# A change to a kernel

A Trainium2 kernel in raw Bass. Each change is traced through the code before it is run; then its result is given, and at the end why.

## The inputs

From the reference program:

~~~python
D_MODEL = 1024
BATCH = 1
SEQ = 256
DEPTH = 1
N_MEM = 256
D_MIX = D_MODEL
D_MLSTM = D_MIX // 2
N_MLSTM_HEADS = 4
MLSTM_HEAD_DIM = D_MLSTM // N_MLSTM_HEADS
MLSTM_CHUNK = 128
CONV_WIDTH = 5
D_GMLP = D_MIX - D_MLSTM
N_GMLP_GROUPS = 4
GMLP_GROUP_DIM = D_GMLP // N_GMLP_GROUPS
GMLP_CHUNK = 128
N_GATES = 4 * N_MLSTM_HEADS
PROJ_COLS = 4 * D_MLSTM + N_GATES + 2 * D_GMLP
N_XATTN_HEADS = 4
XATTN_HEAD_DIM = D_MODEL // N_XATTN_HEADS
N_EXPERT_GROUPS = 4
EXPERTS_PER_GROUP = 8
N_EXPERTS = N_EXPERT_GROUPS * EXPERTS_PER_GROUP
TOP_K_IN_GROUP = 2
D_EXPERT = D_MODEL // 2
MOE_BLOCK = 128
RMS_EPS = 1e-6
LN_EPS = 1e-5
NEG_INIT = -1e30
DEPTH_2 = 2
N_BRANCHES = 3
NORM_EPS = 1e-6
D_HYENA = 512
HYENA_EMB_DIM = 33
HYENA_FILTER_ORDER = 64
HYENA_FAST_DECAY_PCT = 0.3
HYENA_SLOW_DECAY_PCT = 1.5
HYENA_DECAY_TARGET = 1e-2
GLA_HEADS = 4
GLA_KEY_DIM = 512
GLA_VALUE_DIM = 512
GLA_HEAD_K = GLA_KEY_DIM // GLA_HEADS
GLA_HEAD_V = GLA_VALUE_DIM // GLA_HEADS
GLA_CHUNK = 64
def setup_inputs(seed=0):
    out = dict(first_inputs(seed))
    for name, value in second_inputs(seed + 1).items():
        if name != "x":
            out[name + "_2"] = value
    return out
def setup_inputs(seed=0):
    import zlib
    import numpy as np
    out = dict(_drawn_inputs(seed))
    spreads = {}
    factors = {'conv_b': 4.993, 'b_rg': 8.0, 'ln_v_b': 5.698}
    for name, (base, spread) in spreads.items():
        noise = np.random.default_rng([zlib.crc32(name.encode()), seed]).standard_normal(out[name].shape)
        drawn = base * np.exp(spread * noise) if base else spread * noise
        out[name] = jnp.asarray(drawn.astype(out[name].dtype))
    for name, factor in factors.items():
        out[name] = (out[name] * factor).astype(out[name].dtype)
    return out
~~~

## The kernel

This version passes the check below. Parts that the changes do not touch are left out, as marked.

~~~python
import concourse.bass as bass
from concourse import mybir
import contextlib
import numpy as np
F32 = mybir.dt.float32
F32R = mybir.dt.float32r
BF16 = mybir.dt.bfloat16
I32 = mybir.dt.int32
ALU = mybir.AluOpType
ACT = mybir.ActivationFunctionType
AX = mybir.AxisListType
T = 256
# ... lines 13 to 16 left out
U_MOE = 33
GROUPS = 16
UNITS_PER_GROUP = 12
U_B2 = U_MOE + GROUPS * UNITS_PER_GROUP
# ... lines 21 to 27 left out
N_UNITS = U_B2 + (2 * L_CHUNKS + 1) // 2
# ... lines 29 to 48 left out
def constants():
    s = np.arange(128)[:, None]
    t = np.arange(128)[None, :]
    c = np.zeros((128, N_CON), np.float32)
    def put(name, a):
        c[:a.shape[0], CON[name]:CON[name] + a.shape[1]] = a
    put("ident", (s == t).astype(np.float32))
    put("ones", np.ones((128, 128), np.float32))
    put("le", (s <= t).astype(np.float32))
    put("ge", (s >= t).astype(np.float32))
    put("lt", (s < t).astype(np.float32))
    put("mf", np.where(s <= t, 0.0, NEG).astype(np.float32))
    put("mb", np.where(s >= t, 0.0, NEG).astype(np.float32))
    oh = np.zeros((4, 4, 128), np.float32)
# ... lines 63 to 65 left out
    put("iota", np.broadcast_to(np.arange(64, dtype=np.float32)[None], (128, 64)))
    le = (s <= t).astype(np.float32)
    cf = np.concatenate([le - le[:, 63:64], le[:, 63:64], 1.0 - le[:, 63:64]], axis=1)
    ge = (s >= t).astype(np.float32)
    cb = np.concatenate([ge - ge[:, 64:65], ge[:, 64:65], 1.0 - ge[:, 64:65]], axis=1)
    put("cf", cf.astype(np.float32))
    put("cb", cb.astype(np.float32))
    m1 = np.ones((128, 128), np.float32)
# ... lines 74 to 76 left out
    put("m2", np.concatenate([(s > t).astype(np.float32)[:64, :64]] * 2, axis=0))
    edge = np.ones((4, 16), np.float32)
# ... lines 79 to 83 left out
    put("lrone", ((s == 16) | (s == 48)).astype(np.float32))
    put("edge", np.broadcast_to(edge.reshape(1, 64), (128, 64)))
    return c
def dft_tables():
    s = np.arange(256, dtype=np.float64)[:, None]
    w = 2.0 * np.pi * (np.arange(256, dtype=np.float64)[None, :] + 0.5) / 512.0
    a = s * w
    out = np.zeros((128, 4, 2, 256), np.float32)
    out[:, 0] = np.cos(a).reshape(2, 128, 256).transpose(1, 0, 2)
    out[:, 1] = np.sin(a).reshape(2, 128, 256).transpose(1, 0, 2)
    out[:, 2] = (np.cos(a).T / 256.0).reshape(2, 128, 256).transpose(1, 0, 2)
    out[:, 3] = (np.sin(a).T / 256.0).reshape(2, 128, 256).transpose(1, 0, 2)
    return out.reshape(128, 2048)
def filter_tables():
    L = T
    t = np.linspace(0.0, 1.0, L, dtype=np.float32)[:, None]
    w = (2.0 * np.pi * np.arange(L, dtype=np.float32)[:, None] / L).astype(np.float32)
    f = np.linspace(1e-4, 15, 16, dtype=np.float32)[None, :]
    ang = (f * w).astype(np.float32)
    z = np.concatenate([t, np.cos(ang), -np.sin(ang)], axis=-1).astype(np.float32)
    mx, mn = np.log(1e-2) / 0.3, np.log(1e-2) / 1.5
    deltas = np.linspace(mn, mx, 512, dtype=np.float32)
    decay = np.exp(-t * np.abs(deltas)).astype(np.float32)
    return np.ascontiguousarray(z.T), np.ascontiguousarray(decay.reshape(2, 128, 512).transpose(1, 0, 2).reshape(128, 1024))
class Signal:
    def __init__(self, nc, name, step=1):
        self.sem, self.step, self.n, self.at, self.known = nc.alloc_semaphore(name), step, 0, {}, False
    def up(self, *event):
        self.n += self.step
        if event:
            assert self.at.setdefault(event, self.n) == self.n, (self.sem.name, event)
        return self.sem, self.step
# ... lines 116 to 121 left out
class Port:
    def __init__(self, engine=None):
        self.engine, self.met, self.chunk = engine, {}, 0
    def wait_ge(self, sem, value):
        if self.met.get(sem.name, 0) < value:
            self.met[sem.name] = value
            if self.engine:
                self.engine.wait_ge(sem, value)
    def then_inc(self, sem, step):
        return self
    def matmul(self, *a, **k):
        return self.engine.matmul(*a, **k) if self.engine else self
# ... lines 134 to 161 left out
    def dma_start(self, *a):
        return self.engine.dma_start(*a) if self.engine else self
# ... lines 164 to 180 left out
BASE = 16896
R = 7
NH = 6
LAHEAD = 4
CAP = 64
WARM = 12
B2 = 2 * U_B2
MAGIC = 1.5 * 2.0 ** 23
C1, C2 = 6.28125, float(np.float32(2 * np.pi - 6.28125))
C3 = float(np.float32(2 * np.pi - 6.28125 - np.float64(np.float32(C2))))
PI_LO = float(np.nextafter(np.float32(np.pi), np.float32(0)))
SC = 128 ** -0.5
XS = 256 ** -0.5
CON_WIDTH = {"iota": 64, "onehot": 512, "cf": 130, "cb": 130, "m2": 64, "edge": 64, "lrone": 1}
LOW_ON_POOL = {1, 3} | {B2 + l * L_CHUNKS + L_AT[n] + i for l, n, i in
                        ((0, "v", 0), (0, "v", 3), (0, "g", 0), (0, "g", 2),
# ... lines 197 to 205 stand in the diff
    home = {u: u % R for u in range(U_MOE)}
    home.update(FIRST_HOMES)
    follow, u = {}, max(FIRST_HOMES) + 1
    for v in range(U_MOE, U_B2):
        slot = home[v]
        if u < LAST_UNIT.get(slot, N_UNITS):
            home[u] = slot
            follow[v] = u
            u += 1
    assert u == U_B2 + R
    for u in range(u, N_UNITS):
        home[u] = home[u - R]
    return home, follow
class Region:
    def __init__(self, nc, start, end):
        self.nc, self.o, self.end = nc, start, end
    def __call__(self, name, shape, dt=F32, keep=True):
        n = 2 if dt == BF16 else 4
        for w in shape[1:]:
            n *= w
        t = self.nc.alloc_sbuf_tensor_at(name, shape, dt, offset=self.o)
        if keep:
            self.o += (n + 31) // 32 * 32
        assert self.o <= self.end, (name, self.o, self.end)
        return t
class Memory:
    def __init__(self, nc):
        def at(name, shape, off, dt=F32):
            return nc.alloc_sbuf_tensor_at(name, shape, dt, offset=off)
        fix = Region(nc, BASE, 229344)
# ... lines 236 to 238 left out
        LA_AT = fix.o
# ... lines 240 to 253 left out
        self.RING = fix("RING", [128, R, 2048], keep=False)
        self.RINGL = fix("RINGL", [128, R, 2048], F32R)
        Z, ZEND = fix.o, fix.end
        self.P = [nc.alloc_psum_tensor(f"P{i}", [128, 512], F32) for i in range(8)]
        z = Region(nc, Z, ZEND)
        self.KT = z("KT", [128, 8, 256])
        self.MEM = z("MEM", [128, 2, 1024], keep=False)
# ... lines 261 to 272 left out
        self.GV = z("GV", [128, 2, 512], keep=False)
# ... lines 274 to 289 left out
        WF_AT = Z + 34816
        WR_AT = WF_AT + 16384
        assert WR_AT + 8192 <= K1_AT - 8192
        z = Region(nc, Z, K1_AT - 8192)
        XT_AT = z.o
        self.XT = z("XT", [128, 2, 8, 256])
        self.ST = z("ST", [128, 2, 2, 256], F32R)
        GS_AT = z.o
        self.GS = z("GS", [128, 512])
        self.HT = z("HT", [128, 4, 128])
        self.YSH = z("YSH", [128, 1024], F32R)
        self.SS = z("SS", [128, 2, 256], F32R)
        self.SW = z("SW", [128, 2, 256])
        self.RS = z("RS", [128, 7, 64])
        self.MB = z("MB", [128, 2, 32], BF16)
        self.YSL = at("YSL", [128, 1024], CONS_AT + 4 * CON["le"], F32R)
        assert CON["le"] + 1024 <= CON["iota"]
        assert z.o <= WF_AT
# ... lines 308 to 320 stand in the diff
        self.WR = zr("WR", [128, 8, 40])
        self.WRH = zr("WRH", [128, 8, 40], F32R)
        self.WRL = zr("WRL", [128, 8, 40], F32R)
        self.LGT = zr("LGT", [40, 256])
        self.LG = zr("LG", [128, 2, 40])
        self.BRB = zr("BRB", [128, 40])
        self.BRD = zr("BRD", [40, 40])
        self.LTB = zr("LTB", [128, 128], BF16)
        self.ONB = zr("ONB", [128, 128], BF16)
        self.RXH = at("RXH", [128, 4, 256], Z + 16384, F32R)
        self.RXL = at("RXL", [128, 4, 256], Z + 28672, F32R)
        self.RUH = at("RUH", [128, 4, 256], Z, F32R)
        self.RUL = at("RUL", [128, 4, 256], Z + 4096, F32R)
        self.RT = at("RT", [128, 5, 80], Z + 16384)
        self.NHI = at("NHI", [128, 2, 1024], HB_AT, F32R)
        self.NLO = at("NLO", [128, 2, 1024], LB_AT, F32R)
        self.XN2 = at("XN2", [128, 2, 1024], WF_AT + 4096)
        self.H32 = at("H32", [128, 8, 256], XT_AT)
        self.WF = at("WF", [128, 4, 1024], WF_AT + 4096)
        assert WF_AT + 4096 + 16384 <= K1_AT - 8192
        self.GF = at("GF", [128, 2, 512], GS_AT)
# ... lines 342 to 350 stand in the diff
        self.GSB = b2("GSB", [128, 2, 512])
        self.X0 = b2("X0", [128, 4, 256])
        self.ZV = b2("ZV", [128, 4, 256])
        self.QPC = b2("QPC", [128, 2, 260])
        self.CVT = b2("CVT", [128, 2, 256])
        QT_AT = b2.o
        self.QT = b2("QT", [128, 4, 256])
        KT_AT = b2.o
        self.KTT = b2("KTT", [128, 4, 256])
        VV_AT = b2.o
        self.VV = b2("VV", [128, 2, 512])
        LAB_AT = b2.o
        self.LAB = b2("LAB", [128, 2, 2, 512])
        QE_AT = b2.o
        self.QE = b2("QE", [128, 2, 2, 130])
        self.KE = b2("KE", [128, 2, 2, 128])
# ... lines 367 to 374 left out
        self.PW = b2("PW", [128, 4, 128], keep=False)
# ... lines 376 to 391 left out
        assert SM_AT + 8192 <= K1_AT
# ... lines 393 to 407 left out
        for name, off in (("ek1", K1_AT), ("ef2", WF_AT + 8192), ("ef1", WF_AT), ("ewr", WR_AT), ("egs", Z + 20480),
                          ("ez", K1_AT - 8192), ("ext", Z + 8192), ("eha", HA_AT), ("ela", LA_AT), ("ew0", WH_AT),
                          ("ew1", WH_AT + 8192), ("ew2", WH_AT + 16384)):
# ... lines 411 to 445 left out
def spread(ap, *shape):
    return ap.unsqueeze(len(ap.shape)).broadcast_to(list(shape))
# ... lines 448 to 450 left out
class Signals:
    def __init__(self, nc):
        self.every = []
        def signal(name, step=1):
            self.every.append(Signal(nc, name, step))
            return self.every[-1]
        self.stream = signal("stream")
        self.unit = signal("unit")
        self.turned = signal("turned")
        self.turn = signal("turn")
        self.product = signal("product")
# ... lines 462 to 477 left out
        self.scale = signal("scale")
        self.norm_lo = signal("norm_lo")
        self.act_lo = signal("act_lo")
        self.drain = signal("drain")
        self.vec = signal("vec")
        self.conv = signal("conv")
        self.count = signal("count")
        self.resid = signal("resid")
        self.merged = signal("merged")
        self.gen_v = signal("gen_v")
        self.lo_p = signal("lo_p")
        self.cleared_p = signal("cleared_p")
        self.gained = signal("gained")
        self.pooled = signal("pooled")
        self.waved = signal("waved")
        self.landed = {name: signal(f"landed_{name}", 16) for name in (*range(R), *EXTRA)}
# ... lines 494 to 502 stand in the diff
        return self.lo_p if c in LOW_ON_POOL else self.lo
    def counted(self):
        for sig in self.every:
            sig.known, sig.total, sig.n = True, sig.n, 0
def fetch(e, m, s, A, u):
    e.dma_start(m.slot[m.home[u]], A["ws"][u]).then_inc(*s.landed[m.home[u]].up(u))
def hi_half(e, m, s, c):
    e.wait_ge(*s.landed[m.home[c // 2]][c // 2])
    if c >= B2 + NH or NH <= c < B2:
        e.wait_ge(*s.stream[c - NH])
    elif c >= B2:
        slot = f"ew{(c - B2) // 2}"
        e.wait_ge(*s.unit[max(u for u in range(U_MOE, U_B2) if m.home[u] == slot)])
    e.activation(m.hi(c), m.raw(c), ACT.Copy).then_inc(*s.hi.up(c))
def hi_halves(e, m, s, first, end):
# ... lines 518 to 526 left out
def square(e, m, s, x, column, scale, *event, width=512):
    n = s.square.n
    e.wait_ge(s.square.sem, n - 1)
    e.activation(m.JNK[:, n % 2 if n > 1 else 0, 0:width], x, ACT.Square, bias=0.0, scale=scale,
# ... lines 531 to 561 left out
def rstd_diagonal(e, m, s, tag, t, before=None):
# ... lines 563 to 883 left out
def scalar_mixer(e, m, s):
# ... lines 885 to 905 left out
    for kind in range(4):
        e.activation((m.IG if kind < 2 else m.FG)[:, kind % 2, :], m.P[m.bank[4]][32 * kind:32 * kind + 4, 0:256],
                     ACT.Identity, bias=m.par("gate_b", p=4, p0=32 * kind), scale=1.0).then_inc(*s.evac.up("gate", kind))
# ... lines 909 to 943 left out
    e.activation(rt, rt, ACT.Ln, bias=1.0).then_inc(*s.func.up("log f"))
# ... lines 945 to 953 left out
    for d in range(2):
        ta, tb = slice(d * 128, d * 128 + 128), slice((1 - d) * 128, (1 - d) * 128 + 128)
        e.activation(m.KWR[:, d, :], m.IG[:, d, ta], ACT.Exp, bias=at_end(m.NC[0:4, :, :], d, d)).then_inc(*s.func.up("kwr", d))
        e.activation(m.SI[:, d, :], m.NC[0:4, d, tb], ACT.Exp, bias=m.SM[0:4, 16 + d:17 + d]).then_inc(*s.func.up("si", d))
# ... lines 958 to 1043 left out
def scalar_conv_in(e, m, s, i):
# ... lines 1045 to 1050 left out
    e.activation(m.QK[:, i, :], bank[:, 0:256], ACT.Identity, bias=m.par("conv_b", i),
# ... lines 1052 to 1340 left out
def sync_attend(e, m, s, A):
# ... lines 1342 to 1345 left out
    e.dma_start(m.WR[:, :, :], A["wr"]).then_inc(*s.wr_in.up(0))
    for u in range(30, U_MOE):
# ... lines 1348 to 1374 left out
def tensor_attend(e, m, s):
# ... lines 1376 to 1380 left out
    b = m.next_bank("bias")
    e.wait_ge(*s.vec["bias diagonal"])
    for sig, event in m.free[b]:
        e.wait_ge(*sig[event])
    e.matmul(m.P[b][:, 0:40], m.con("ones", p=40), m.BRD[:, :], start=True, stop=True).then_inc(*s.product.up("bias"))
    m.free[b] = [(s.drain, ("bias",))]
# ... lines 1387 to 1489 left out
def scalar_att_exp(e, m, s, h):
# ... lines 1491 to 1494 left out
    for t in range(2):
        p = e.activation(m.PX[:, h % 2, t, :], m.P[4 + h % 2][:, t * 256:(t + 1) * 256], ACT.Exp, bias=sm[:, 2 + t:3 + t],
# ... lines 1497 to 1503 left out
def vector_attend(e, m, s):
# ... lines 1505 to 1507 left out
    e.tensor_scalar(m.BRD[:, :], m.con("ident", 0, 40, p=40), m.par("br", p=40), None,
                    ALU.mult).then_inc(*s.vec.up("bias diagonal"))
# ... lines 1510 to 1512 left out
    e.wait_ge(*s.product["bias"])
    e.tensor_copy(m.BRB[:, :], m.P[m.bank["bias"]][:, 0:40]).then_inc(*s.drain.up("bias"))
    lo_halves(e, m, s, 53, 55)
    for h in range(4):
        if h == 3:
            e.wait_ge(*s.wr_in[0])
# ... lines 1519 to 1615 left out
def tensor_route(e, m, s):
    b = m.next_bank("logits")
    assert b != 1
# ... lines 1619 to 1694 left out
def numbered(e, m, s, rest, tag):
    shape = list(rest.shape)
    io = m.con("iota", 0, shape[2]).unsqueeze(1).broadcast_to(shape)
# ... lines 1698 to 1702 left out
def one_hot(e, m, s, rest, index, hot, tag):
    shape = list(rest.shape)
    io = m.con("iota", 0, shape[2]).unsqueeze(1).broadcast_to(shape)
# ... lines 1706 to 1711 left out
def vector_route(e, m, s):
# ... lines 1713 to 1718 left out
    e.wait_ge(*s.drain["bias"])
# ... lines 1720 to 1766 left out
def vector_route_weights(e, m, s):
# ... lines 1768 to 1779 left out
    e.reciprocal(pt, pt).then_inc(*s.vec.up("group weight"))
    e.wait_ge(*s.func["expert exp"])
    e.tensor_scalar(w1, qd, 1.0, None, ALU.add).then_inc(*s.vec.up("w1 under"))
    e.wait_ge(*s.vec["w1 under"])
    e.reciprocal(w1, w1).then_inc(*s.vec.up("w1 over"))
    e.wait_ge(*s.vec["w1 over"])
    e.tensor_tensor(w1, w1, pt, ALU.mult).then_inc(*s.vec.up("w1"))
    e.wait_ge(*s.vec["w1"])
    e.tensor_tensor(w2, w1, qd, ALU.mult).then_inc(*s.vec.up("w2"))
    e.wait_ge(*s.vec["w2"])
    for t in range(2):
        e.tensor_scalar(weights[:, t, :], one[:, t, :], w1[:, t:t + 1], None, ALU.mult).then_inc(*s.vec.up("weight 1", t))
        e.wait_ge(*s.vec["weight 1", t])
        e.scalar_tensor_tensor(weights[:, t, :], two[:, t, :], w2[:, t:t + 1], weights[:, t, :], ALU.mult,
                               ALU.add).then_inc(*s.vec.up("weight", t))
    e.wait_ge(*s.vec["weight", 1])
# ... lines 1796 to 1802 stand in the diff
FILTER_SINE = ((6,), (14,), (), ())
def filter_steps(steps, g):
    n = g - FILTER_FIRST
    return [(n // 4, i) for i in steps[n % 4]] if 0 <= n < 8 else []
def gather_steps(g):
    G = g // 2 + 1
    return [(G, i) for i in ((4, 5) if g % 2 else (2, 3))] if G < GROUPS // 2 else []
def turn_steps(g):
    G = 0 if g == 0 else g // 2 + 1
    return [(G, 7), (G, 8)] if (g == 0 or g % 2) and G < GROUPS // 2 else []
ALL_PARTS = ((0, 0), (0, 1), (1, 0), (1, 1))
def combine_parts(g, late):
    if g == 0 or g == GROUPS - 1:
        return ()
    if g == GROUPS - 2:
        return ALL_PARTS[2:] if late else ALL_PARTS[:2]
    return ALL_PARTS if late else ()
def sync_experts(e, m, s, A):
    e.wait_ge(*s.product["places"])
    e.wait_ge(*s.vec["places"])
    fetch(e, m, s, A, 51)
    for v in range(U_MOE, U_B2):
        if v == first_unit(14):
            watch_count(e, m, s)
        if v == first_unit(15):
            sync_general(e, m, s, A)
# ... lines 1829 to 1852 stand in the diff
        if g == GROUPS - 2:
            watch_count(e, m, s)
        for which in range(2):
            for kp in range(4):
                tensor_products(e, m, s, g, which, kp)
        for G, step in gather_steps(g):
            tensor_prepare(e, m, s, G, step)
        for t, n in combine_parts(g, False):
            tensor_combine_part(e, m, s, g - 1, t, n)
        b = m.next_misc(("hidden", g))
        e.wait_ge(*s.drain["hidden", g])
        for sig, event in m.free[b]:
            e.wait_ge(*sig[event])
        for k in range(4):
            p = e.transpose(m.P[b][:, k * 128:(k + 1) * 128], m.GS[:, k * 128:(k + 1) * 128], m.con("ident"))
        p.then_inc(*s.turn.up("hidden", g))
# ... lines 1869 to 1927 left out
def tensor_products(e, m, s, g, which, kp):
    G, r, u = g // 2, (g // 2) % 2, first_unit(g) + 4 * which + kp
# ... lines 1930 to 1940 left out
    p.then_inc(*s.unit.up(u))
    if kp == 3:
        m.free[which] = [(s.drain, ("hidden", g))] if which else [(s.evac, ("silu", g))]
def tensor_down(e, m, s, g, k):
    u = first_unit(g) + 8 + k
# ... lines 1946 to 1954 left out
    p.then_inc(*s.unit.up(u))
# ... lines 1956 to 1958 left out
    for t in range(2):
        for n in range(2):
            tensor_combine_part(e, m, s, g, t, n)
def tensor_combine_part(e, m, s, g, t, n):
    b = m.next_misc(("combined", g, t, n))
    place = m.ST[:, (g // 2) % 2, g % 2, t * 128:(t + 1) * 128]
    e.wait_ge(*s.drain["places", g // 2, g % 2])
    e.wait_ge(*s.evac["y", g, n])
    for sig, event in m.free[b]:
        e.wait_ge(*sig[event])
    e.matmul(m.P[b][:, :], place, m.YSH[:, n * 512:(n + 1) * 512], start=True, stop=False)
    e.wait_ge(*s.drain["y", g, n])
    e.matmul(m.P[b][:, :], place, m.YSL[:, n * 512:(n + 1) * 512], start=False,
             stop=True).then_inc(*s.combined.up(g, t, n))
    m.free[b] = [(s.drain, ("moe", g, t, n))]
def tensor_filter(e, m, s, l, i):
# ... lines 1975 to 1995 stand in the diff
                 stop=True).then_inc(*s.product.up("taps", l, t, n))
        m.free[b] = [(s.drain, ("taps", l, t, n))]
    if 22 <= i < 26:
# ... lines 1999 to 2005 stand in the diff
            p = e.matmul(m.P[b][:, :], m.TF[:, kind, t, h * 128:(h + 1) * 128], m.HF[:, kind, t, :], start=t == 0,
# ... lines 2007 to 2019 stand in the diff
        e.activation(m.GS[:, :], m.P[0][:, :], ACT.Silu).then_inc(*s.evac.up("silu", g))
        e.wait_ge(*s.turn["hidden", g])
        if g:
            e.wait_ge(*s.unit[first_unit(g) - 1])
        e.activation(m.HT[:, :, :], m.P[m.bank["hidden", g]][:, :].rearrange("p (k s) -> p k s", k=4),
                     ACT.Copy).then_inc(*s.evac.up("hidden", g))
        for G, step in turn_steps(g):
            scalar_prepare(e, m, s, G, step)
        for l, i in filter_steps(FILTER_PRODUCTS, g):
            scalar_filter(e, m, s, l, i)
        e.wait_ge(*s.unit[first_unit(g) + 11])
        if g:
            e.wait_ge(*s.combined[g - 1, 1, 1])
        e.wait_ge(*s.evac["weights", g // 2, g % 2])
        for n in range(2):
            e.activation(m.YSH[:, n * 512:(n + 1) * 512], m.P[2 + n][:, :], ACT.Copy,
                         scale=slot_weight(m, g)).then_inc(*s.evac.up("y", g, n))
        if g == GROUPS - 2:
            scalar_general(e, m, s)
def slot_weight(m, g):
    c = 184 + 2 * ((g // 2) % 2) + g % 2
    return m.SM[:, c:c + 1]
def scalar_prepare(e, m, s, G, step):
    h = step - 7
    e.wait_ge(*s.turn["swt", G, h])
    e.wait_ge(*s.square.now)
    if G:
        e.wait_ge(*s.evac["weights", G - 1, h])
    if G > 1:
        e.wait_ge(*s.drain["y", 2 * G - 4 + h, 1])
    e.activation(m.JNK[:, h, 0:256], m.P[m.bank["swt", G, h]][:, 0:256], ACT.Copy,
                 accum_out=slot_weight(m, 2 * G + h)).then_inc(*s.evac.up("weights", G, h))
def scalar_filter(e, m, s, l, i):
    if i in (6, 14):
        e.wait_ge(*s.vec["sine", l, i - 6])
        e.activation(m.FA[:, :], m.FA[:, :], ACT.Sin).then_inc(*s.func.up("sine", l, i - 6))
# ... lines 2056 to 2062 stand in the diff
    watch_count(e, m, s)
    gpsimd_general(e, m, s)
    e.wait_ge(*s.evac["filter", 0, 1, 1])
    e.wait_ge(*s.combined[GROUPS - 2, 1, 1])
    e.tensor_copy(m.K0[:, :, :, :], m.K0W[:, :, :, :]).then_inc(*s.gained.up("filter"))
def vector_experts(e, m, s):
    vector_prepare(e, m, s, 0, 1)
    vector_norm_rest(e, m, s, 1)
    for k in range(8):
        e.wait_ge(*s.gathered[(0, 3) if k == 7 else ("first", k)])
        e.tensor_scalar(m.XT[:, 0, k, :], first_part(m, k), m.par("g_moe", k), None, ALU.mult).then_inc(*s.drain.up(*first_event(k)))
    most = route_row(m, 6, 1)
    e.tensor_reduce(most, m.P[1][:, 192:224], AX.X, ALU.max).then_inc(*s.count.up("most"))
    e.wait_ge(*s.count["most"])
    e.tensor_copy(m.CNT[:, 0:1], most).then_inc(*s.count.up("ready"))
    vector_route_weights(e, m, s)
    vector_prepare(e, m, s, 0, 6)
    vector_prepare(e, m, s, 1, 1)
    for g in range(GROUPS):
# ... lines 2082 to 2089 left out
        e.wait_ge(*s.unit[first_unit(g) + 7])
# ... lines 2091 to 2101 left out
        e.wait_ge(*s.unit[first_unit(g) + 11])
# ... lines 2103 to 2112 left out
def vector_prepare(e, m, s, G, step):
    pair = slice(4 * G, 4 * G + 4)
    if step == 1:
# ... lines 2116 to 2119 left out
        for t in range(2):
            p = e.tensor_tensor(m.SS[:, t, :].rearrange("p (e c) -> p e c", e=4),
                                m.con("iota").unsqueeze(1).broadcast_to([128, 4, 64]),
                                spread(route_32(m, 1)[:, t, pair], 128, 4, 64), ALU.is_equal)
        p.then_inc(*s.vec.up("slots", G))
    if step in (2, 3, 4, 5):
        q = step - 2
        e.wait_ge(*s.gathered[G, q])
        if G > 1:
            e.wait_ge(*s.unit[first_unit(2 * G - 3) + 7])
        if G % 2:
            e.wait_ge(*s.unit[39])
# ... lines 2132 to 2157 left out
def vector_filter(e, m, s, l, i):
    if 0 <= i < 7 or 8 <= i < 15:
# ... lines 2160 to 2162 left out
        if j == 0:
            e.wait_ge(*s.product["sine", l, first])
            if l:
                e.wait_ge(*s.product["filter", 0, 1, 1])
            e.tensor_scalar(m.FA[:, :], m.P[m.bank["sine", l, first]][0:64, 0:256], hp(2 if first else 0),
                            hp(3 if first else 1), ALU.add, ALU.mult).then_inc(*s.drain.up("sine", l, first))
        if j == 1:
            e.wait_ge(*s.drain["sine", l, first])
            e.tensor_scalar(m.FB[:, :], m.FA[:, :], 1.0 / (2 * np.pi), MAGIC, ALU.mult,
                            ALU.add).then_inc(*s.vec.up("turns", l, first))
        if j == 2:
            e.wait_ge(*s.vec["turns", l, first])
            e.tensor_scalar(m.FB[:, :], m.FB[:, :], -MAGIC, None, ALU.add).then_inc(*s.vec.up("reduce", l, first, 2))
        if 3 <= j < 6:
            e.wait_ge(*s.vec["reduce", l, first, j - 1])
            e.scalar_tensor_tensor(m.FA[:, :], m.FB[:, :], -(C1, C2, C3)[j - 3], m.FA[:, :], ALU.mult,
                                   ALU.add).then_inc(*s.vec.up("reduce", l, first, j))
        if j == 6:
            e.wait_ge(*s.vec["reduce", l, first, 5])
            e.tensor_scalar(m.FA[:, :], m.FA[:, :], PI_LO, -PI_LO, ALU.min, ALU.max).then_inc(*s.vec.up("sine", l, first))
# ... lines 2183 to 2189 stand in the diff
        t = i - 20
# ... lines 2191 to 2197 stand in the diff
            e.wait_ge(*s.vec["even", l, 0])
        e.tensor_tensor(m.XTMP[:, :], m.HF[:, 0, t, :], m.HF[:, 1, t, :], ALU.add)
        e.tensor_tensor(m.HF[:, 1, t, :], m.HF[:, 0, t, :], m.HF[:, 1, t, :], ALU.subtract).then_inc(*s.vec.up("odd", l, t))
        e.wait_ge(*s.vec["odd", l, t])
        e.tensor_copy(m.HF[:, 0, t, :], m.XTMP[:, :]).then_inc(*(s.vec.up("even", l, t)))
def watch_count(e, m, s):
    e.wait_ge(*s.count["ready"])
    e.watch(m.CNT[0:1, 0:1])
def sync_general(e, m, s, A):
    with e.overflow(CAP):
        e.wait_ge(*s.combined[GROUPS - 2, 1, 1])
        e.wait_ge(*s.evac["filter", 1, 1, 1])
        e.wait_ge(*s.gen_a["rows"])
        for ex in range(32):
            u = U_MOE + (ex // 2) * UNITS_PER_GROUP
            parts = A["ws"][u:u + 12].rearrange("k p (e c) -> p k e c", e=2)[:, :, ex % 2, :]
# ... lines 2214 to 2268 left out
def vector_general(e, m, s):
    with e.overflow(CAP):
        e.wait_ge(*s.combined[GROUPS - 2, 1, 1])
        e.wait_ge(*s.evac["filter", 1, 1, 1])
# ... lines 2273 to 2318 left out
def sync_layer(e, m, s, A, l):
    first = lambda name, i=0: chunk_of(l, name, i) // 2
    start = U_B2 if l == 0 else first("v")
    e.wait_ge(*(s.stream[chunk_of(0, "ffn", 61)] if l else s.unit[U_B2 - 1]))
# ... lines 2323 to 2326 left out
    e.dma_start(m.TAB[:, :, :, :], A["dft"]).then_inc(*s.tab_in.up(l))
# ... lines 2328 to 2502 left out
def tensor_decay(e, m, s, l, t):
    for d in range(2):
# ... lines 2505 to 2509 left out
        e.matmul(m.P[b][:, :], m.LRT[32 * d:32 * d + 17, t * 128:(t + 1) * 128], m.W2A[32 * d:32 * d + 17, :], start=True,
                 stop=True).then_inc(*s.product.up("decay", l, t, d))
        m.free[b] = [(s.drain, ("decay", l, t, d))]
def tensor_gla_sums(e, m, s, l, h):
    for d in range(2):
# ... lines 2515 to 2517 left out
        for t in range(2):
            e.wait_ge(*s.vec["log decay", l, t])
# ... lines 2520 to 2661 left out
def scalar_layer(e, m, s, l):
    mix, ffn = f"mix{l}", f"ffn{l}"
    chunk = lambda name, i=0: chunk_of(l, name, i)
    before = (l - 1, 1)
# ... lines 2666 to 2696 left out
    if l == 0:
        e.wait_ge(*s.gained["filter"])
# ... lines 2699 to 2721 left out
    e.activation(m.LRT[:, :], m.P[m.bank[c]][:, 0:256], ACT.Identity, bias=m.con("lrone"),
# ... lines 2723 to 2730 left out
    for t in range(2):
        v = m.LAB[:, t, :, :]
        e.wait_ge(*s.drain["decay", l, t, 1])
        e.activation(v, v, ACT.Exp, scale=-1.0).then_inc(*s.func.up("exp decay", l, t))
        e.wait_ge(*s.func["exp decay", l, t])
        e.activation(v, v, ACT.Ln, bias=1.0).then_inc(*s.func.up("log decay", l, t))
# ... lines 2737 to 2824 left out
    for i in range(22):
# ... lines 2826 to 2839 left out
        e.activation(m.CVT[:, r, :], m.P[m.bank[c]][:, 0:256], ACT.Identity, bias=m.par(f"fcb{l}", i),
# ... lines 2841 to 2890 left out
def scalar_hyena(e, m, s, l, i):
# ... lines 2892 to 2901 left out
    e.activation(hyena_part(m, i), bank[:, 0:256], ACT.Identity, bias=m.par(f"hcb{l}", i),
# ... lines 2903 to 2906 left out
    before = {"pb": None, "gb": "pb", "hb": "gb"}[which]
# ... lines 2908 to 2931 left out
def gpsimd_layer(e, m, s, l):
    low = [c for c in sorted(LOW_ON_POOL) if chunk_of(l, "v") <= c < chunk_of(l, "ffn")]
    tail = [c for c in sorted(LOW_ON_POOL) if c >= chunk_of(1, "v") and c < chunk_of(1, "g")] if l == 0 else []
    e.wait_ge(*(s.stream[chunk_of(0, "ffn", 61)] if l else s.unit[U_B2 - 1]))
# ... lines 2936 to 3012 left out
def vector_layer(e, m, s, l):
# ... lines 3014 to 3058 left out
    for t in range(2):
        e.wait_ge(*s.func["log decay", l, t])
        e.tensor_scalar(m.LAB[:, t, :, :], m.LAB[:, t, :, :], -1.0 / 16.0, -1.0, ALU.mult,
                        ALU.max).then_inc(*s.vec.up("log decay", l, t))
# ... lines 3063 to 3159 left out
def vector_final_norm(e, m, s):
# ... lines 3161 to 3171 left out
    for n in range(2):
        for t in range(2):
            x = m.X[:, t, n * 512:(n + 1) * 512]
            e.wait_ge(*s.g_final_in[0])
# ... lines 3176 to 3182 left out
def vector_decay(e, m, s, l, t):
    for d in range(2):
        e.wait_ge(*s.product["decay", l, t, d])
        e.wait_ge(*s.vec["pooled", l, 3])
        e.tensor_scalar(m.LAB[:, t, d, :], m.P[4 + 2 * t + d][:, :], -20.0, None, ALU.max).then_inc(*s.drain.up("decay", l, t, d))
# ... lines 3188 to 3222 left out
def vector_gla_weights(e, m, s, l, h):
# ... lines 3224 to 3226 left out
    e.tensor_tensor(m.ATT[:, :, :], sv[:, :, 0:128], m.con("m1").unsqueeze(1).broadcast_to([128, 2, 128]), ALU.mult)
    e.tensor_tensor(m.AT2[:, :, :], sv[:, :, 128:192], m.con("m2").unsqueeze(1).broadcast_to([128, 2, 64]),
# ... lines 3229 to 3240 left out
        product = m.P[m.bank[chunks[0], t]][:, :]
# ... lines 3242 to 3253 left out
def vector_spectrum(e, m, s, l, h):
# ... lines 3255 to 3257 left out
    if l == 0:
        e.wait_ge(*s.gained["filter"])
# ... lines 3260 to 3263 left out
    e.tensor_tensor(m.TMP[:, 0, :], zs, KF[:, 1, h, :], ALU.mult).then_inc(*s.vec.up("spectrum", l, h))
    e.tensor_tensor(m.YY[:, 1, h, :], zs, KF[:, 0, h, :], ALU.mult).then_inc(*s.drain.up("spectrum", l, h, 1))
    e.tensor_tensor(m.TMP[:, 1, :], zr, KF[:, 1, h, :], ALU.mult).then_inc(*s.drain.up("spectrum", l, h, 0))
def sync_program(e, m, s, A):
    sync_start(e, m, s, A)
    sync_attend(e, m, s, A)
    sync_experts(e, m, s, A)
    sync_layer(e, m, s, A, 0)
    sync_layer(e, m, s, A, 1)
    sync_end(e, m, s, A)
def tensor_program(e, m, s):
    m.begin()
    tensor_mixer(e, m, s)
    tensor_attend(e, m, s)
    tensor_route(e, m, s)
    tensor_experts(e, m, s)
# ... lines 3280 to 3290 stand in the diff
def vector_program(e, m, s):
    vector_mixer(e, m, s)
    vector_attend(e, m, s)
    vector_route(e, m, s)
    vector_experts(e, m, s)
    vector_between(e, m, s)
    vector_layer(e, m, s, 0)
    vector_layer(e, m, s, 1)
def gpsimd_program(e, m, s):
    gpsimd_start(e, m, s)
    gpsimd_mixer(e, m, s)
    gpsimd_experts(e, m, s)
    gpsimd_between(e, m, s)
    gpsimd_layer(e, m, s, 0)
    gpsimd_layer(e, m, s, 1)
# ... lines 3306 to 3312 stand in the diff
    s.counted()
    with nc.Block() as block:
        @block.sync
        def _(e):
# ... lines 3317 to 3323 stand in the diff
        @block.gpsimd
        def _(e):
            gpsimd_program(Port(e), m, s)
        @block.tensor
        def _(e):
            tensor_program(Port(e), m, s)
    assert all(sig.n == sig.total for sig in s.every)
def host_arrays(I):
    ws = np.zeros((N_UNITS, 128, 2048), np.float32)
    flat = ws.reshape(N_UNITS, 128, 2, 1024)
    def put(c, a):
        flat[c // 2, :, c % 2, :] = a.reshape(128, 1024)
    def kt(w):
        return w.reshape(-1, 128, w.shape[1]).transpose(1, 0, 2)
    def t_cols(c, w, col, n):
        for i in range(n):
# ... lines 3340 to 3344 left out
    w, kvx = I["w_in"][0], I["w_kv_x"][0]
    gates = np.zeros((1024, 128), np.float32)
# ... lines 3347 to 3358 left out
    for h in range(2):
        n_cols(31 + 4 * h, kvx, 1024 + 512 * h)
        n_cols(39 + 4 * h, I["w_out"][0], 512 * h, (2, 3, 0, 1))
        n_cols(57 + 4 * h, I["w_o_x"][0], 512 * h)
    t_cols(47, kvx, 768, 2)
    t_cols(49, I["w_q_x"][0], 0, 8)
    for g in range(GROUPS):
        u = U_MOE + g * UNITS_PER_GROUP
        for m, name in enumerate(("w_gate", "w_up")):
            a = I[name][0][2 * g:2 * g + 2].reshape(2, 4, 2, 128, 512)
            ws[u + 4 * m:u + 4 * m + 4] = a.transpose(1, 3, 0, 2, 4).reshape(4, 128, 2048)
        a = I["w_down"][0][2 * g:2 * g + 2].reshape(2, 4, 128, 1024)
        ws[u + 8:u + 12] = a.transpose(1, 2, 0, 3).reshape(4, 128, 2048)
    for l in range(2):
        c0 = 2 * U_B2 + l * L_CHUNKS
        at = lambda n: c0 + L_AT[n]
        w2 = I["w_in_2"][l]
# ... lines 3376 to 3381 left out
        lr = np.zeros((1024, 128), np.float32)
# ... lines 3383 to 3386 left out
        for b, (n, src) in enumerate((("pb", "pool"), ("gb", "gla"), ("hb", "hyena"))):
            gate0 = 4128 + 1024 * {"hyena": 0, "gla": 1, "pool": 2}[src]
            br = I[f"w_br_{src}_2"][l]
# ... lines 3390 to 3392 left out
        for h in range(2):
            n_cols(at("wo") + 4 * h, I["w_out_2"][l], 512 * h)
        up, dn = I["ffn_w_up_2"][l], kt(I["ffn_w_down_2"][l])
# ... lines 3396 to 3409 left out
    gw2 = np.zeros((2, 49, 512), np.float32)
    for l in range(2):
        for d in range(2):
            gw2[l, 32 * d:32 * d + 16] = I["gla_gate_w2_2"][l, d]
            gw2[l, 32 * d + 16] = I["gla_gate_b_2"][l, d]
    par = np.zeros((128, N_PAR), np.float32)
    def vec(name, v):
        v = v.reshape(-1, 128).T if v.size >= 128 else v.reshape(-1, 1)
        par[:v.shape[0], PAR[name]:PAR[name] + v.shape[1]] = v
    for n in ("g_mix", "g_mem", "g_xattn", "g_moe", "g_head", "conv_w", "conv_b"):
        vec(n, I[n][0])
    for i, kind in enumerate((0, 2, 1, 3)):
        par[32 * i:32 * i + 4, PAR["gate_b"]] = I["gate_b"][0][4 * kind:4 * kind + 4]
    par[0:40, PAR["br"]] = np.concatenate([I["b_rg"][0], np.full(4, NEG, np.float32), I["b_re"][0]])
    vec("gfin", I["g_final"])
    for l in range(2):
        vec(f"mix_pre{l}", I["norm_mix_pre_2"][l])
        vec(f"ffn_pre{l}", I["norm_ffn_pre_2"][l])
        vec(f"hcw{l}", I["hy_conv_w_2"][l])
        vec(f"hcb{l}", I["hy_conv_b_2"][l])
        for i, n in enumerate(("b1", "freq1", "b2", "freq2")):
            par[0:64, PAR[f"hf{l}"] + i] = I[f"hy_filt_{n}_2"][l]
        vec(f"gla_norm{l}", I["gla_norm_2"][l])
# ... lines 3433 to 3438 stand in the diff
        "w_sT": I["w_s"][0].transpose(2, 0, 1),
# ... lines 3440 to 3447 stand in the diff
    import numpy as _np
    import concourse.bacc as _bacc
    from concourse import mybir as _mybir
    from concourse.bass_utils import run_bass_kernel_spmd as _run
    nc = _bacc.Bacc("TRN2", target_bir_lowering=False, num_devices=1)
    arrays, args = {}, {}
    for name, a in host_arrays({k: _np.asarray(v) for k, v in inputs.items()}).items():
        arrays[f"in_{name}_dram"] = a
        args[name] = nc.dram_tensor(f"in_{name}_dram", a.shape, _mybir.dt.from_np(a.dtype), kind="ExternalInput").ap()
    args["out"] = nc.dram_tensor("out_0_dram", (1, 256, 1024), _mybir.dt.float32, kind="ExternalOutput").ap()
    program(nc, args)
    r = _run(nc, [arrays], core_ids=[0])
    return r.results[0]["out_0_dram"]
~~~

## The check

Each version is built for the chip and then run in the instruction-level simulator with its race detector on. The run must end, and the outputs must be finite and agree with the reference within bounds. A version can fail by a data race, a semaphore race, a deadlock, NaN or inf, wrong values, a read of memory that it has not written, or a refusal by the build. The simulator fills memory that was never written with NaN and refuses most reads of bytes that still belong to an earlier tile.

## Change 1, to the kernel above

~~~diff
--- before.py
+++ after.py
@@ -197,9 +197,9 @@
                          (1, "v", 0), (1, "v", 1), (1, "v", 3), (1, "g", 0), (1, "g", 2),
                          (0, "ffn", 12), (1, "ffn", 12))}
 EXTRA = ("ek1", "egs", "ez", "ef2", "ef1", "ext", "eha", "ela", "ew0", "ew1", "ew2", "ewr")
-ONCE = U_MOE + 12
-LAST_UNIT = {"egs": ONCE, "ext": ONCE, "ef1": U_MOE + 28, "ef2": U_MOE + 28, "eha": U_MOE + 28, "ela": U_MOE + 28,
-             "ewr": U_MOE + 28, "ek1": U_MOE + 6 * UNITS_PER_GROUP, "ez": U_B2, "ew0": U_B2, "ew1": U_B2, "ew2": U_B2}
+ONCE, TABLES_FREE, K1_FREE = U_MOE + 12, U_MOE + 5 * UNITS_PER_GROUP, U_MOE + 13 * UNITS_PER_GROUP
+LAST_UNIT = {"egs": ONCE, "ext": ONCE, "ef1": TABLES_FREE, "ef2": TABLES_FREE, "eha": TABLES_FREE, "ela": TABLES_FREE,
+             "ewr": TABLES_FREE, "ek1": K1_FREE, "ez": U_B2, "ew0": U_B2, "ew1": U_B2, "ew2": U_B2}
 FIRST_HOMES = {33: "ek1", 34: "egs", 35: "ez", 36: "ef2", 37: "ef1", 38: 5, 40: 6, 41: "eha", 42: "ela", 43: 0, 39: "ext",
                44: 1, 45: "ew0", 46: 2, 47: 3, 48: 4, 49: "ew1", 50: "ew2", 51: "ewr"}
 def homes():
@@ -308,13 +308,10 @@
         z.o = WF_AT
         self.GF2 = z("GF2", [128, 1024], keep=False)
         self.HF = z("HF", [128, 2, 2, 512])
-        self.HBI = z("HBI", [1, 512])
         self.XTMP = z("XTMP", [128, 512])
-        self.W3 = z("W3", [64, 1024])
-        assert z.o == WR_AT
-        self.ZP = z("ZP", [33, 256])
-        self.W1 = z("W1", [33, 64])
-        self.W2 = z("W2", [64, 64])
+        self.FW = z("FW", [64, 2048])
+        self.W3, self.HBI, self.ZP = self.FW[:, 0:1024], self.FW[0:1, 1024:1536], self.FW[0:33, 1536:1792]
+        self.W1, self.W2 = (self.FW[0:n, c:c + 128].rearrange("p (l n) -> p l n", l=2) for n, c in ((33, 1792), (64, 1920)))
         self.FA = z("FA", [64, 256])
         self.FB = z("FB", [64, 256])
         zr = Region(nc, WR_AT, z.end)
@@ -342,9 +339,9 @@
         self.HTF = at("HTF", [128, 4, 256], GS_AT + 4096)
         self.K0W = at("K0W", [128, 2, 2, 512], HA_AT)
         self.K0 = at("K0", [128, 2, 2, 512], HB_AT)
-        z = Region(nc, LA_AT, LA_AT + 8192)
-        self.TF = z("TF", [128, 2, 2, 256])
-        self.DEC = z("DEC", [128, 2, 512])
+        self.TABLES = at("TABLES", [128, 2048], LA_AT)
+        self.TF = self.TABLES[:, 0:1024].rearrange("p (k t c) -> p k t c", k=2, t=2)
+        self.DEC = self.TABLES[:, 1024:2048].rearrange("p (t c) -> p t c", t=2)
         self.K1 = at("K1", [128, 2, 2, 512], K1_AT)
         b2 = Region(nc, Z, K1_AT)
         self.MG = b2("MG", [128, 2, 1024])
@@ -494,9 +491,7 @@
         self.x_in, self.x1_in, self.ident_in, self.par_in = (signal(n, 16) for n in ("x_in", "x1_in", "ident_in", "par_in"))
         self.mem0_in, self.mem1_in, self.con_in = (signal(n, 16) for n in ("mem0_in", "mem1_in", "con_in"))
         self.ln_g_in, self.ln_b_in, self.b_s_in, self.w_s_in = (signal(n, 16) for n in ("ln_g_in", "ln_b_in", "b_s_in", "w_s_in"))
-        self.wr_in, self.dft_in, self.decay_in = (signal(n, 16) for n in ("wr_in", "dft_in", "decay_in"))
-        self.g_final_in, self.zpos_in, self.hbias_in = (signal(n, 16) for n in ("g_final_in", "zpos_in", "hbias_in"))
-        self.hw1_in, self.hw2_in, self.hw3_in = (signal(n, 16) for n in ("hw1_in", "hw2_in", "hw3_in"))
+        self.wr_in, self.tables_in, self.fw_in, self.g_final_in = (signal(n, 16) for n in ("wr_in", "tables_in", "fw_in", "g_final_in"))
         self.gw2_in, self.pool_w_in, self.tab_in = (signal(n, 16) for n in ("gw2_in", "pool_w_in", "tab_in"))
         self.gain_in, self.gen_in, self.out = (signal(n, 16) for n in ("gain_in", "gen_in", "out"))
     def lo_of(self, c):
@@ -1796,7 +1791,7 @@
     e.scalar_tensor_tensor(route_32(m, 2), route_32(m, 1), float(CAP), weights, ALU.is_ge, ALU.mult).then_inc(*s.vec.up("left over"))
 def first_unit(g):
     return U_MOE + g * UNITS_PER_GROUP
-FILTER_FIRST = 4
+FILTER_FIRST = 7
 FILTER_PRODUCTS = ((0,), (8,), (16, 17, 18, 19), (22, 23, 24, 25))
 FILTER_LATE = ((0,), (8,), (16, 17, 18, 19), ())
 FILTER_EARLY = ((1, 2, 3, 4, 5, 6), (9, 10, 11, 12, 13, 14), (20, 21), ())
@@ -1829,24 +1824,7 @@
         if v in m.follow:
             e.wait_ge(*s.unit[v])
             fetch(e, m, s, A, m.follow[v])
-        if v == first_unit(3):
-            sync_tables(e, m, s, A)
-            sync_filter(e, m, s, A, 0)
-        if v == first_unit(8):
-            sync_filter(e, m, s, A, 1)
     e.dma_start(m.GF2[:, :], A["g_final"].partition_broadcast(128)).then_inc(*s.g_final_in.up(0))
-def sync_tables(e, m, s, A):
-    e.wait_ge(*s.unit[60])
-    e.dma_start(m.TF[:, :, :, :], A["dft"][:, 0:1024]).then_inc(*s.dft_in.up(0))
-    e.dma_start(m.DEC[:, :, :], A["decay"]).then_inc(*s.decay_in.up(0))
-    e.dma_start(m.ZP[:, :], A["zpos"]).then_inc(*s.zpos_in.up(0))
-def sync_filter(e, m, s, A, l):
-    if l:
-        e.wait_ge(*s.product["filter", 0, 1, 1])
-    e.dma_start(m.W1[:, :], A["hw1"][l]).then_inc(*s.hw1_in.up(l))
-    e.dma_start(m.W2[:, :], A["hw2"][l]).then_inc(*s.hw2_in.up(l))
-    e.dma_start(m.W3[:, :], A["hw3"][l]).then_inc(*s.hw3_in.up(l))
-    e.dma_start(m.HBI[:, :], A["hbias"][l].unsqueeze(0)).then_inc(*s.hbias_in.up(l))
 def tensor_experts(e, m, s):
     tensor_gather_first(e, m, s)
     for g in range(GROUPS):
@@ -1975,21 +1953,20 @@
     if i in (0, 8):
         b = m.next_misc(("sine", l, i))
         if i == 0:
-            e.wait_ge(*s.hw1_in[l])
-            e.wait_ge(*s.zpos_in[0])
+            e.wait_ge(*s.fw_in[0])
         else:
-            e.wait_ge(*s.hw2_in[l])
+            e.wait_ge(*s.fw_in[0])
             e.wait_ge(*s.func["sine", l, 0])
         for sig, event in m.free[b]:
             e.wait_ge(*sig[event])
         x, w = (m.ZP, m.W1) if i == 0 else (m.FA, m.W2)
-        e.matmul(m.P[b][0:64, 0:256], w[:, :], x[:, :], start=True, stop=True).then_inc(*s.product.up("sine", l, i))
+        e.matmul(m.P[b][0:64, 0:256], w[:, l, :], x[:, :], start=True, stop=True).then_inc(*s.product.up("sine", l, i))
         m.free[b] = [(s.drain, ("sine", l, i))]
     if 16 <= i < 20:
         t, n = (i - 16) // 2, i % 2
         b = m.next_misc(("filter", l, t, n))
         e.wait_ge(*s.func["sine", l, 8])
-        e.wait_ge(*s.hw3_in[l])
+        e.wait_ge(*s.fw_in[l])
         for sig, event in m.free[b]:
             e.wait_ge(*sig[event])
         e.matmul(m.P[b][:, :], m.FA[:, t * 128:(t + 1) * 128], m.W3[:, n * 512:(n + 1) * 512], start=True,
@@ -1999,7 +1976,7 @@
         kind, h = (i - 22) // 2, i % 2
         b = m.next_misc(("spectrum", l, kind, h))
         e.wait_ge(*s.vec["even", l, 1])
-        e.wait_ge(*s.dft_in[0])
+        e.wait_ge(*s.tables_in[0])
         for sig, event in m.free[b]:
             e.wait_ge(*sig[event])
         for t in range(2):
@@ -2007,13 +1984,25 @@
                          stop=t == 1)
         p.then_inc(*s.product.up("filter", l, kind, h))
         m.free[b] = [(s.evac, ("filter", l, kind, h))]
-def scalar_experts(e, m, s):
+def scalar_tables(e, m, s, A):
+    e.wait_ge(*s.unit[TABLES_FREE - 1])
+    e.dma_start(m.TABLES[:, :], A["ftabs"]).then_inc(*s.tables_in.up(0))
+    e.dma_start(m.FW[:, :], A["fw"][0]).then_inc(*s.fw_in.up(0))
+def scalar_filter_weights(e, m, s, A):
+    e.wait_ge(*s.product["filter", 0, 1, 1])
+    e.wait_ge(*s.vec["bias", 0])
+    e.dma_start(m.FW[:, 0:1536], A["fw"][1][:, 0:1536]).then_inc(*s.fw_in.up(1))
+def scalar_experts(e, m, s, A):
     e.preload_act_table_set("silu_and_others")
     for g in range(GROUPS):
         if g == GROUPS - 2:
             watch_count(e, m, s)
         for l, i in filter_steps(FILTER_SINE, g - 1):
             scalar_filter(e, m, s, l, i)
+        if g == FILTER_FIRST - 1:
+            scalar_tables(e, m, s, A)
+        if g == FILTER_FIRST + 4:
+            scalar_filter_weights(e, m, s, A)
         e.wait_ge(*s.unit[first_unit(g) + 3])
         if g:
             e.wait_ge(*s.turn["hidden", g - 1])
@@ -2056,7 +2045,7 @@
     if 22 <= i < 26:
         kind, h = (i - 22) // 2, i % 2
         e.wait_ge(*s.product["filter", l, kind, h])
-        e.wait_ge(*s.unit[first_unit(7)])
+        e.wait_ge(*s.unit[(K1_FREE if l else TABLES_FREE) - 1])
         e.activation((m.K1 if l else m.K0W)[:, kind, h, :], m.P[m.bank["spectrum", l, kind, h]][:, :],
                      ACT.Copy).then_inc(*s.evac.up("filter", l, kind, h))
 def gpsimd_experts(e, m, s):
@@ -2183,7 +2172,7 @@
     if 16 <= i < 20:
         t, n = (i - 16) // 2, i % 2
         e.wait_ge(*s.product["taps", l, t, n])
-        e.wait_ge(*s.decay_in[0])
+        e.wait_ge(*s.tables_in[0])
         e.tensor_tensor(m.HF[:, n, t, :], m.P[m.bank["filter", l, t, n]][:, :], m.DEC[:, t, :],
                         ALU.mult).then_inc(*s.drain.up("taps", l, t, n))
     if i in (20, 21):
@@ -2191,7 +2180,7 @@
         if t == 0:
             e.wait_ge(*s.drain["taps", l, 1, 1])
             e.memset(m.HF[0:1, 1, 0, :], 0.0).then_inc(*s.vec.up("no tap", l))
-            e.wait_ge(*s.hbias_in[l])
+            e.wait_ge(*s.fw_in[l])
             e.tensor_tensor(m.HF[0:1, 0, 0, :], m.HF[0:1, 0, 0, :], m.HBI[:, :], ALU.add).then_inc(*s.vec.up("bias", l))
             e.wait_ge(*s.vec["bias", l])
         else:
@@ -3280,11 +3269,11 @@
     tensor_between(e, m, s)
     tensor_layer(e, m, s, 0)
     tensor_layer(e, m, s, 1)
-def scalar_program(e, m, s):
+def scalar_program(e, m, s, A):
     scalar_mixer(e, m, s)
     scalar_attend(e, m, s)
     scalar_route(e, m, s)
-    scalar_experts(e, m, s)
+    scalar_experts(e, m, s, A)
     scalar_between(e, m, s)
     scalar_layer(e, m, s, 0)
     scalar_layer(e, m, s, 1)
@@ -3306,7 +3295,7 @@
 def program(nc, A):
     m, s = Memory(nc), Signals(nc)
     tensor_program(Port(), m, s)
-    scalar_program(Port(), m, s)
+    scalar_program(Port(), m, s, A)
     vector_program(Port(), m, s)
     gpsimd_program(Port(), m, s)
     sync_program(Port(), m, s, A)
@@ -3317,7 +3306,7 @@
             sync_program(Port(e), m, s, A)
         @block.scalar
         def _(e):
-            scalar_program(Port(e), m, s)
+            scalar_program(Port(e), m, s, A)
         @block.vector
         def _(e):
             vector_program(Port(e), m, s)
@@ -3433,6 +3422,13 @@
         vec(f"pool_s{l}", I["pool_scale_2"][l])
         vec(f"fcw{l}", I["ffn_conv_w_2"][l])
         vec(f"fcb{l}", I["ffn_conv_b_2"][l])
+    dft, (zpos, decay) = dft_tables(), filter_tables()
+    fw = np.zeros((2, 64, 2048), np.float32)
+    fw[:, :, 0:1024], fw[:, 0, 1024:1536] = I["hy_filt_w3_2"], I["hy_bias_2"]
+    fw[:, 0:33, 1536:1792] = zpos
+    for l in range(2):
+        fw[:, 0:33, 1792 + 64 * l:1856 + 64 * l] = I["hy_filt_w1_2"][l]
+        fw[:, :, 1920 + 64 * l:1984 + 64 * l] = I["hy_filt_w2_2"][l]
     out = {
         "x": I["x"][0].reshape(2, 128, 1024), "mem": I["mem"][0].reshape(2, 128, 1024), "ws": ws, "par": par,
         "con": constants(), "ln_g": I["ln_v_g"][0], "ln_b": I["ln_v_b"][0], "b_s": I["b_s"],
@@ -3440,8 +3436,7 @@
         "wr": kt(np.concatenate([I["w_rg"][0], np.zeros((1024, 4), np.float32), I["w_re"][0]], axis=1)),
         "gw2": gw2, "pool_w": I["pool_w_2"].transpose(0, 2, 1, 3), "g_final": I["g_final"],
         "post": np.stack([I["norm_mix_post_2"], I["norm_ffn_post_2"]], axis=1),
-        "dft": dft_tables(), "decay": filter_tables()[1], "zpos": filter_tables()[0],
-        "hw1": I["hy_filt_w1_2"], "hw2": I["hy_filt_w2_2"], "hw3": I["hy_filt_w3_2"], "hbias": I["hy_bias_2"],
+        "dft": dft, "ftabs": np.concatenate([dft[:, 0:1024], decay], axis=1), "fw": fw,
     }
     return {k: np.ascontiguousarray(v) for k, v in out.items()}
 def kernel(**inputs):
~~~

### Trace

1. Hunks in order.
 - `LAST_UNIT`: ef1, ef2, eha, ela and ewr retire at `TABLES_FREE` = 33+60 = 93 (was 61). ek1 retires at `K1_FREE` = 33+156 = 189 (was 105).
 - Memory: HBI, W3, ZP, W1 and W2 become views of `FW` [64, 2048]; XTMP, FA and FB move.
 - `TF`, `DEC` become views of `TABLES` at `LA_AT`.
 - Signals: seven input semaphores become `tables_in` and `fw_in`.
 - `FILTER_FIRST` 4 to 7.
 - `sync_tables`, `sync_filter` and their waits are removed.
 - `tensor_filter`: new waits, `w[:, l, :]`.
 - `scalar_tables`, `scalar_filter_weights` are added; ACT now issues three DMAs.
 - `scalar_filter`: the wait before writing K0W/K1.
 - `vector_filter`: waits on `tables_in`, `fw_in`.
 - `A` is passed to the scalar program.
 - Host: `ftabs`, `fw` packed.

2. Does `assert u == U_B2 + R` still hold? The loop has 192 values of v and u starts at 52. A v yields no u only when its slot is retired, and a retired slot never holds a later unit. The 12 extra slots lose one v each if all retire inside the loop: 52+192-12 = 232 = 225+7. For ef1, ef2, eha, ela, ewr, u reaches 93 while v is in the seventies, and their resident unit is at most 92, so each meets its skip. ek1 meets its skip near u = 189. ez and ew0 to ew2 skip once u reaches 225. Units 225 to 231 follow the last unit of each ring slot, so they fill seven distinct slots and `home[u - R]` stays good. The assert closes.

3. Layout in bytes from WF_AT: HF 0 to 8192, XTMP to 10240, FW (2048 floats) to 18432, FA to 19456, FB to 20480. WR_AT is WF_AT+16384, so FB ends at WR_AT+4096, inside ewr's 8192. Could FW's top 2048 bytes or FA/FB meet the router buffers of `zr`? Unit 51 is already fetched over them through ewr, so they are dead by then. Everything lies in ef1, ef2 and ewr, all retired at 93. The removed `assert z.o == WR_AT` described the old layout only.

4. `TABLES` is 8192 bytes, the ela slot; K0W is eha. Who writes last before the scalar DMA? `scalar_tables` runs at g = 6 after `e.wait_ge(*s.unit[TABLES_FREE - 1])`, unit 92, the last of group 4. The tensor engine raised it after the matmul reading that slot; scalar had already waited unit 104 at g = 5. No unit of 93 or above is fetched into these five slots. WAR and WAW are both ordered, and there is no stall.

5. Views. `dft` is [p, kind, t, 256], and its first 1024 columns rearranged as (k t c) with k=2, t=2 match `m.TF[:, kind, t, ...]`. Decay (t c) matches DEC. In FW, W1 is columns 1792 to 1919 and W2 1920 to 2047, each (l n) with n = 64; the host writes `1792 + 64 * l` and `1920 + 64 * l` from layer l. The zpos broadcast is (33, 256) at 1536 to 1791; the bias is row 0, columns 1024 to 1535. The host broadcasts both layers' W1/W2 into fw[0], the copy loaded whole. All 64×2048 elements are defined, zeros included. Each operand starts at partition 0, as matmul and VectorE allow.

6. First trips. At g = 6 ACT issues `tables_in.up(0)` and `fw_in.up(0)`, each to 16. At g = 7 (n = 0) tensor waits `fw_in[0]`, multiplies W1 by ZP, and raises the sine product; vector writes FA only after it, so FA/FB writes inherit the order behind unit 92. Vector's taps wait `tables_in[0]` before DEC, and HF is first written there. At n = 3, g = 10, the spectrum waits `tables_in[0]` before TF. The DMA skill page allows SBUF loads from the ACT queue, and the full 16 means the data has landed.

7. Does the second fw DMA race? At g = 11 it writes `m.FW[:, 0:1536]`, W3 and HBI. The last l=0 W3 reads are matmuls before product ("filter", 0, 1, 1), and matmuls complete in program order by the Trainium skill's TensorE page. The HBI read is covered by `e.wait_ge(*s.vec["bias", 0])`. Layer 1's sine products at g = 11 and 12 read columns 1536 up, disjoint from the write. W3 and HBI for l=1 wait `fw_in[1]` = 32.

8. Can the two DMAs on `fw_in` satisfy one wait of 16 together? The DMA page warns of two in flight on one semaphore. Here tensor's wait for 16 precedes the product and vector's precedes "bias", and scalar waits both before issuing the second. The first has reached 16 and every wait for 16 is past; the skipped re-waits in `Port.met` issue nothing. It closes.

9. Does scalar block on something later? At g = 11, the product is already waited by the g = 10 evacuations, and vec ("bias", 0) precedes "even", on which that product depends. The l=1 W3 need is at n = 6, g = 13. No cycle.

10. K0W evacuates at g = 10 after unit 92. K1 evacuates at g = 14 after `K1_FREE - 1` = 188, the last unit of group 12, already passed by scalar. ek1 holds nothing of 189 or above.

11. The filter now ends at g = 14, where `watch_count`, split combines and the general path sit. Scalar's evacuation there comes before its wait on `combined[13, 1, 1]` and before `scalar_general` at the loop's end, so misc banks taken by the spectrum products are released without needing a later combine. The exact place of `tensor_filter` and `tensor_general` is left out. On what is printed, vector and sync general wait evac ("filter", 1, 1, 1), which scalar raises earlier in the same trip.

12. `GF2` overwrites the first 4096 bytes of HF after sync's loop. With about 11 live slots the last followed v is at least 220, in group 15; its `unit` comes after the g = 14 spectrum matmuls if those sit in tensor's loop at g = 14. The b2 region's layer starts wait unit 224. `gpsimd_experts` copies K0W only after evac ("filter", 0, 1, 1). All later than the shifted filter.

13. Dry counting: `scalar_program(Port(), m, s, A)` gives the same `up` sequence as the real pass; `Port.dma_start` returns the port, whose `then_inc` exists. The removed signals' printed uses are all replaced, and `A["dft"]` stays for `sync_layer`.

14. Weighing: no fault found. The riskiest new access is the partial FW reload on one shared semaphore, closed by `e.wait_ge(*s.vec["bias", 0])` with the product wait. The remaining doubt is the omitted order at g = 14. The forecast is a pass.

Verdict before the run: it passes the check (chance of passing: 86 in 100).

### Result

The version passed the check. It also gave the right result on a Trainium2 chip.

## Why change 1 passed

A near version read memory that it had not written, or went out of bounds:

~~~text
RuntimeError: Attempt to read data for sbuf tensor DEC_134 (id: 91) accessed memory that's potentially conflicting with
  - TABLES_132 (line 226, 
~~~

From that version to this one:

~~~diff
--- before.py
+++ after.py
@@ -340,8 +340,7 @@
         self.K0W = at("K0W", [128, 2, 2, 512], HA_AT)
         self.K0 = at("K0", [128, 2, 2, 512], HB_AT)
-        z = Region(nc, LA_AT, LA_AT + 8192)
-        self.TABLES = z("TABLES", [128, 2048], keep=False)
-        self.TF = z("TF", [128, 2, 2, 256])
-        self.DEC = z("DEC", [128, 2, 512])
+        self.TABLES = at("TABLES", [128, 2048], LA_AT)
+        self.TF = self.TABLES[:, 0:1024].rearrange("p (k t c) -> p k t c", k=2, t=2)
+        self.DEC = self.TABLES[:, 1024:2048].rearrange("p (t c) -> p t c", t=2)
         self.K1 = at("K1", [128, 2, 2, 512], K1_AT)
         b2 = Region(nc, Z, K1_AT)
~~~

The easiest place to break is the combined load. `scalar_tables` fills the 8192 bytes at `LA_AT` with `e.dma_start(m.TABLES[:, :], A["ftabs"])`, while the readers name `m.DEC[:, t, :]` and `m.TF[:, kind, t, ...]`. This version makes both slices of the written tensor: `self.TF = self.TABLES[:, 0:1024].rearrange(...)` and `self.DEC = self.TABLES[:, 1024:2048].rearrange(...)`.

The near version allocated three tensors. `keep=False` left the region's offset unmoved, so TF and DEC lay over TABLES at offsets 0 and 4096: the right addresses under other names. Its message names exactly that pair, a read of `DEC_134` conflicting with `TABLES_132`. The likely reader is the tap multiply, since the printed spectrum read of TF comes later.

The deciding rule comes from the message: the simulator refuses most reads of bytes under one tensor's name while they still belong to another allocated over them.

FW follows the same pattern with slices for W3, HBI, ZP, W1 and W2. Its reload is ordered by `e.wait_ge(*s.product["filter", 0, 1, 1])` and `e.wait_ge(*s.vec["bias", 0])`. The old slot contents are ordered by `e.wait_ge(*s.unit[TABLES_FREE - 1])`.

On a chip the near version would likely read the right bytes; not run.

The trace in hindsight. The forecast was right. Step 5 comes nearest to the deciding line: it matches the TF and DEC views to the packed columns. It never asks whether separately allocated names would fail, and step 14 ranks the FW reload as riskiest, so the rule the near version broke stays unstated. The waits in steps 4, 6, 7 and 8 close other real risks.

Recounted: 232 = 225+7, units 92 and 188, FB's end at WR_AT+4096, and `fw_in` at 16 and 32 all hold.

Steps 11 and 12 rested on the left-out place of `tensor_filter` at g = 14; the pass in the simulator, and the right result on a chip for that run, settle that doubt as far as those runs reach.

To carry over. When several loads are merged into one, check that each old buffer name is a slice of the tensor the merged load writes; a separate allocation at the same address holds the bytes, but this checker refused the read.
